# A change to a kernel

A Trainium2 kernel in Tile. Each change is traced through the code before it is run; then its result is given, and at the end why.

## The inputs

From the reference program:

~~~python
D_MODEL = 1024
BATCH = 1
SEQ = 512
DEPTH = 2
N_MIXERS = 3
MEM_LEN = 256
DA_HEADS = 8
DA_HEAD_DIM = 64
DA_QBLOCK = 128
ROPE_THETA = 10000.0
POOL_WINDOWS = (2, 4, 8, 16)
POOL_GROUPS = len(POOL_WINDOWS)
POOL_GROUP_DIM = D_MODEL // POOL_GROUPS
RET_HEADS = 4
RET_QK_DIM = D_MODEL // RET_HEADS
RET_V_DIM = 2 * RET_QK_DIM
RET_CHUNK = 128
XA_HEADS = 4
XA_HEAD_DIM = D_MODEL // XA_HEADS
D_FF = 2816
DEEPNORM_ALPHA = (2 * DEPTH) ** 0.25
DEEPNORM_BETA = (8 * DEPTH) ** -0.25
LN_EPS = 1e-5
N_DA = len(range(0, DEPTH, N_MIXERS))
N_POOL = len(range(1, DEPTH, N_MIXERS))
N_RET = len(range(2, DEPTH, N_MIXERS))
kernel_name = "hybrid_diffattn_pool_retention_deepnorm"
_drawn_inputs = setup_inputs
def setup_inputs(seed: int = 0) -> dict:
    key = jax.random.key(seed)
    ks = jax.random.split(key, 24)
    f32 = jnp.float32
    D, F = D_MODEL, D_FF
    nrm = lambda k, shape, std: jax.random.normal(k, shape, f32) * std
    x = nrm(ks[0], (BATCH, SEQ, D), 1.0)
    mem = nrm(ks[1], (BATCH, MEM_LEN, D), 1.0)
    offset = jax.random.randint(ks[2], (BATCH, 1), 0, 4096, dtype=jnp.int32)
    positions = (jnp.arange(SEQ, dtype=jnp.int32)[None, :] + offset).astype(jnp.int32)
    ffn_w_in = nrm(ks[3], (DEPTH, 2, D, 2 * F), D ** -0.5)
    ffn_w_out = nrm(ks[4], (DEPTH, 2, F, D), F ** -0.5 * DEEPNORM_BETA)
    ln_g = 1.0 + nrm(ks[5], (DEPTH, 4, D), 0.02)
    ln_b = nrm(ks[6], (DEPTH, 4, D), 0.02)
    da_w_qkv = nrm(ks[7], (N_DA, D, 3 * DA_HEADS * 2 * DA_HEAD_DIM), D ** -0.5)
    da_w_o = nrm(ks[8], (N_DA, DA_HEADS * 2 * DA_HEAD_DIM, D),
                 (DA_HEADS * 2 * DA_HEAD_DIM) ** -0.5 * DEEPNORM_BETA)
    da_lam_q = nrm(ks[9], (N_DA, 2, DA_HEAD_DIM), 0.1)
    da_lam_k = nrm(ks[10], (N_DA, 2, DA_HEAD_DIM), 0.1)
    da_subln_g = 1.0 + nrm(ks[11], (N_DA, 2 * DA_HEAD_DIM), 0.02)
    pool_w = nrm(ks[12], (N_POOL, POOL_GROUPS, POOL_GROUP_DIM, POOL_GROUP_DIM),
                 POOL_GROUP_DIM ** -0.5 * DEEPNORM_BETA)
    pool_b = nrm(ks[13], (N_POOL, POOL_GROUPS, POOL_GROUP_DIM), 0.02)
    pool_scale = 1.0 + nrm(ks[14], (N_POOL, D), 0.02)
    ret_w_qkvg = nrm(ks[15], (N_RET, D, 2 * RET_HEADS * RET_QK_DIM + 2 * RET_HEADS * RET_V_DIM),
                     D ** -0.5)
    ret_w_o = nrm(ks[16], (N_RET, RET_HEADS * RET_V_DIM, D),
                  (RET_HEADS * RET_V_DIM) ** -0.5 * DEEPNORM_BETA)
    xa_wq = nrm(ks[17], (DEPTH, D, D), D ** -0.5)
    xa_wkv = nrm(ks[18], (DEPTH, D, 2 * D), D ** -0.5)
    xa_wo = nrm(ks[19], (DEPTH, D, D), D ** -0.5 * DEEPNORM_BETA)
    return {"x": x, "mem": mem, "positions": positions,
            "ffn_w_in": ffn_w_in, "ffn_w_out": ffn_w_out, "ln_g": ln_g, "ln_b": ln_b,
            "da_w_qkv": da_w_qkv, "da_w_o": da_w_o, "da_lam_q": da_lam_q,
            "da_lam_k": da_lam_k, "da_subln_g": da_subln_g,
            "pool_w": pool_w, "pool_b": pool_b, "pool_scale": pool_scale,
            "ret_w_qkvg": ret_w_qkvg, "ret_w_o": ret_w_o,
            "xa_wq": xa_wq, "xa_wkv": xa_wkv, "xa_wo": xa_wo}
def setup_inputs(seed=0):
    import zlib
    import numpy as np
    out = dict(_drawn_inputs(seed))
    spreads = {}
    factors = {'da_lam_q': 8.0, 'da_subln_g': 23.537, 'pool_b': 4.029, 'pool_scale': 25.197}
    for name, (base, spread) in spreads.items():
        noise = np.random.default_rng([zlib.crc32(name.encode()), seed]).standard_normal(out[name].shape)
        drawn = base * np.exp(spread * noise) if base else spread * noise
        out[name] = __import__('jax').numpy.asarray(drawn.astype(out[name].dtype))
    for name, factor in factors.items():
        out[name] = (out[name] * factor).astype(out[name].dtype)
    return out
~~~

## The kernel

This version passes the check below. Parts that the changes do not touch are left out, as marked.

~~~python
import math
from contextlib import ExitStack, contextmanager, nullcontext
import numpy as np
import concourse.bass as bass
import concourse.tile as tile
from concourse import mybir
F32 = mybir.dt.float32
F32R = mybir.dt.float32r
I32 = mybir.dt.int32
AF = mybir.ActivationFunctionType
ALU = mybir.AluOpType
AX = mybir.AxisListType
PSUM = bass.MemoryType.PSUM
P = 128
D = 1024
S = 512
NT = S // P
KC = D // P
DFF = 2816
FC = DFF // P
DEPTH = 2
MEM = 256
ALPHA = (2 * DEPTH) ** 0.25
EPS = 1e-5
DA_H = 8
DA_DK = 64
XA_H = 4
WINDOWS = (2, 4, 8, 16)
LAM_INIT = 0.8 - 0.6 * math.exp(-0.3 * 0)
NEG = -float(2.0**100)
BAND = P + 16
V_FIRST, LEAD, GAP = 6, 6000, 900
W_SC, W_T, W_O, W_E = (1.1, 1.4, 1.8, 2.2), (0.5, 0.7, 0.9, 1.1), (0.4, 0.8, 0.6, 1.1), (0.6, 0.8)
LM, LT, LO, LS = 1, 2, 3, 5
HALVES = (slice(0, DA_DK), slice(DA_DK, P))
FFN_TURNS = (((0, 1, 2), ()), ((3, 4), (0, 1)), ((5, 6), (2, 3)), ((7, 8), (4, 5)), ((9, 10), (6, 7)))
FFN_LAST = (8, 9, 10)
GATES = {"xa": (1, 2)}
LAST = ((0, 0), (0, 1), (1, 0), (1, 1), (0, 2), (1, 2), (0, 3), (1, 3))
TURNS = ((1, 2), (0, 3))
APART, ROUND, LINE = 64, 512, 480
INV_FREQ_BITS = (
    0x3F800000, 0x3F3FF911, 0x3F0FF59A, 0x3ED7E89B, 0x3EA1E89B, 0x3E72D423, 0x3E361887, 0x3E088D77,
    0x3DCCCCCD, 0x3D99940D, 0x3D6655C2, 0x3D2CBA15, 0x3D0186E3, 0x3CC2434F, 0x3C91AD39, 0x3C5A7BF2,
    0x3C23D70A, 0x3BF5B9B0, 0x3BB8449C, 0x3B8A2E77, 0x3B4F3E38, 0x3B1B690D, 0x3AE91528, 0x3AAEC98E,
    0x3A83126F, 0x3A44948C, 0x3A136A16, 0x39DD1725, 0x39A5CB60, 0x3978A815, 0x393A7753, 0x390BD472,
)
def _two_pi_pieces():
    two_pi = 2.0 * math.pi
    pieces, rest = [], two_pi
    for bits in (11, 11, 11):
        e = math.floor(math.log2(abs(rest)))
        unit = 2.0 ** (e - bits + 1)
        c = math.floor(rest / unit) * unit
        pieces.append(c)
        rest -= c
    pieces.append(rest)
    return pieces
def shape_constants():
    p = np.arange(P)
    ident = np.eye(P, dtype=np.float32)
    mask = np.where(p[None, :] > p[:, None], np.float32(NEG), np.float32(0.0)).astype(np.float32)
    quarter, half, e = (p // 32) % 2, (p // 16) % 2, p % 16
    inv = np.array(INV_FREQ_BITS, dtype=np.uint32).view(np.float32)
    rope = np.stack([inv[quarter * 16 + e], np.where(half == 0, -1.0, 1.0)], axis=1).astype(np.float32)
    band = np.zeros((P, 4, 2, BAND), np.float32)
    t = np.arange(BAND)
    for g, w in enumerate(WINDOWS):
        for first in (0, 1):
            cnt = np.minimum(t + 1, w) if first else np.full(BAND, w)
            inside = (t[None, :] >= p[:, None]) & (t[None, :] - p[:, None] < w)
            band[:, g, first, :] = inside * (np.float32(1.0) / cnt.astype(np.float32))[None, :]
            band[:, g, first, :P] -= ident
    return {"ident": ident, "mask": mask, "rope": rope, "band": band}
WAIT = object()
def drain(units):
    for _ in units:
        pass
def few(units, n):
    for _ in range(n):
        next(units, None)
class Trunk:
    def __init__(self, tc, a, out, upto=8):
        self.tc, self.nc, self.a, self.out, self.upto = tc, tc.nc, a, out, upto
        self.side, self.late, self.gates = [], [], []
        self.ln_next_gb, self.kv_bufs = None, 8
    def warm(self, tile, bank, n):
        for _ in range(n):
            self.nc.tensor.matmul(bank, tile[:, :P], tile[:, P:], start=True, stop=True)
    def split(self, hi, lo, src):
        return (
            self.nc.scalar.copy(hi, src),
            self.nc.vector.tensor_sub(lo, src, hi.bitcast(F32)),
        )
    def split_scaled(self, hi, lo, src, scale):
        self.nc.scalar.activation(hi, src, AF.Copy, scale=scale)
        self.nc.vector.scalar_tensor_tensor(
            lo, src, scale, hi.bitcast(F32), ALU.mult, ALU.subtract
        )
    def act(self, tag, shape=(P, S), dtype=F32R):
        return self.phase[tag].tile(list(shape), dtype, tag=tag, name=tag, bufs=self.bufs[tag])
    def pair(self, tag, shape=(P, S)):
        return self.act(tag, shape), self.act(tag, shape)
    def pool(self, name, **k):
        return self.tc.tile_pool(name=name, bufs=1, reuse_waits="tile", **k)
    def pad(self, ctx, nbytes):
        if nbytes:
            pool = ctx.enter_context(self.pool("pad"))
            pool.tile([P, nbytes // 4], F32, tag="pad", name="pad")
    def to_x(self, ctx):
        self.pad(ctx, ROUND - APART)
    def to_w(self, ctx):
        self.pad(ctx, APART)
    @contextmanager
    def phase_pool(self, gain, spare, **bufs):
        self.gain, self.spare, self.bufs, self.phase = gain, spare, bufs, {}
        with ExitStack() as ctx:
            for t in bufs:
                if t == "_x":
                    self.to_x(ctx)
                else:
                    self.phase[t] = self.stage.get(t) or ctx.enter_context(self.pool(t))
            yield
    @contextmanager
    def stage_pools(self, w, raw, order):
        with ExitStack() as ctx:
            self.stage = {}
            for n in order:
                if n == "wh" == order[0]:
                    self.to_w(ctx)
                if n == "mem":
                    self.to_x(ctx)
                self.stage[n] = ctx.enter_context(self.pool(n))
            self.banks = {n: ctx.enter_context(self.pool(n, space=PSUM)) for n in ("px", "py", "yz")}
            self.w_bufs, self.raw_bufs, self.aux_turn = w, raw, 0
            yield
    def raw_tile(self, shape, tag="raw"):
        return self.stage[tag].tile([P] + list(shape), F32, tag=tag, name=tag, bufs=self.raw_bufs[tag])
    def mm(self, name):
        return self.mmp.tile([P, S], F32, tag="mm", name=name)
    def aux(self, name, tag=None):
        if tag is None:
            tag = list(self.banks)[self.aux_turn % 3]
            self.aux_turn += 1
        return self.banks[tag].tile([P, S], F32, tag=tag, name=name, bufs=2)
    def small(self, tag, shape=(P, 2)):
        return self.smallp.tile(list(shape), F32, tag=tag, name=tag)
    def tmp(self, tag, shape=(P, S)):
        return self.act(tag, shape, F32)
    def mm3(self, out, w, x, start, stop, again=False):
        mm = self.nc.tensor.matmul
        self.first_mm = mm(out, w[0], x[0], start=start, stop=False, skip_group_check=again)
        mm(out, w[0], x[1], start=False, stop=False, skip_group_check=again)
        self.last_mm = mm(out, w[1], x[0], start=False, stop=stop, skip_group_check=again)
        return 3 * max(107, out.shape[-1] * 0.42)
    def weave(self, main, side, gap, lead=0):
        self.clock, credit, weight = 0, -lead, 1.0
# ... lines 158 to 166 left out
        self.clock = float("inf")
        drain(side)
    def raw(self, shape, src):
        t = self.raw_tile(shape)
        self.nc.sync.dma_start(t, src)
        return t
    def raw_cols(self, w, c0, width=256):
        raw = self.raw_tile((8, 256))
        self.last_load = self.nc.sync.dma_start(
            raw[:, :, :width], w[:, c0 : c0 + width].rearrange("(k p) n -> p k n", p=P)
        )
        return raw
    def split_weights(self, hi, lo, src):
        if not self.gates:
            return self.split(hi, lo, src)
        gate = self.gates.pop(0)
        act, dve = self.turned if gate == NT and not self.late else self.ends[min(gate, NT - 1)]
        with self.tc.issue_after(act.ins):
            self.nc.scalar.copy(hi, src)
        with self.tc.issue_after(dve.ins):
            self.nc.vector.tensor_sub(lo, src, hi.bitcast(F32))
    def hl(self, shape):
        return (
            self.stage["wh"].tile(shape, F32R, tag="wh", name="wh", bufs=self.w_bufs),
            self.stage["wl"].tile(shape, F32R, tag="wl", name="wl", bufs=self.w_bufs),
        )
    def cols(self, raw, j):
        w = self.hl([P, 8, P])
        self.split_weights(w[0], w[1], raw[:, :, j * P : (j + 1) * P])
        return w
    def raw_heads(self, w, c0):
        raw = self.raw_tile((2, KC, P))
        for j in range(2):
            c = c0 + j * P
            self.nc.sync.dma_start(raw[:, j], w[:, c : c + P].rearrange("(k p) n -> p k n", p=P))
        return raw
    def cols_rope(self, raw, j, wait=False):
        nc = self.nc
        w = self.hl([P, 8, P])
        src = raw[:, j].rearrange("p k (m h q e) -> p (k m) q h e", m=2, h=2, q=2)
        hi, lo = (t.rearrange("p k (m q h e) -> p (k m) q h e", m=2, q=2, h=2) for t in w)
        nc.scalar.copy(hi, src)
        with self.tc.issue_after(self.turned[1].ins) if wait else nullcontext():
            for q in range(2):
                self.last_low = nc.vector.tensor_sub(
                    lo[:, :, q], src[:, :, q], hi[:, :, q].bitcast(F32)
                )
        return w
    def wide(self, raw):
        got = []
        for j in range(0, 8, 4):
            t = self.hl([P, 4, 256])
            self.split_weights(t[0], t[1], raw[:, j : j + 4])
            got += [(t[0][:, i], t[1][:, i]) for i in range(4)]
        return got
    def rows(self, w, k0, kn, c0, homes=None):
        got = []
        for k in range(0, kn, 4):
# ... lines 225 to 240 left out
    def xs(self, k, t0=0, t1=S):
        h, j = divmod(k, 4)
        return self.xh[h][:, j, t0:t1], self.xl[h][:, j, t0:t1]
    def project(self, out, w, parts=((0, S),)):
        for t0, t1 in parts:
            for k in range(KC):
                yield self.mm3(
                    out[:, t0:t1],
                    (w[0][:, k], w[1][:, k]),
                    self.xs(k, t0, t1),
                    start=k == 0,
                    stop=k == KC - 1,
                )
    def load_gains(self, layer, i):
        got = [self.tmp(tag, (P, D)) for tag in self.gain]
        for t, n in zip(got, ("ln_g", "ln_b")):
            self.nc.sync.dma_start(t, self.a[n][layer, i][None].to_broadcast([P, D]))
        return got
    def begin_ln(self, layer, i, scale):
# ... lines 260 to 265 left out
        self.ln_sums = [
            self.smallp.tile([P, 2], F32, tag=f"sums{t}", name="sums", bufs=1) for t in range(NT)
# ... lines 268 to 272 left out
    def ln_add(self, t, half, scale, ps):
        X = self.X[t][:, half * S : (half + 1) * S]
        self.nc.vector.scalar_tensor_tensor(
            X, X, scale, ps, ALU.mult, ALU.add, accum_out=self.ln_sums[t][:, half : half + 1]
        )
# ... lines 278 to 291 left out
        nc.scalar.activation(var, var, AF.Copy, scale=1.0 / D, bias=EPS * self.ln_scale**2)
# ... lines 293 to 305 left out
    def last_summed(self, c0, ps):
# ... lines 307 to 314 left out
        nc.vector.scalar_tensor_tensor(x, x, 1.0, ps, ALU.mult, ALU.add, accum_out=e["s"][:, k : k + 1])
# ... lines 316 to 339 left out
        last = nc.vector.scalar_tensor_tensor(e["c"], e["d"], e["m0"], e["c"], ALU.mult, ALU.add)
# ... lines 341 to 345 left out
        for y, c in zip(self.end_y, halves):
            nc.vector.scalar_tensor_tensor(X[:, c], y, e["var"], b[:, c], ALU.mult, ALU.add)
            nc.sync.dma_start(self.out[(NT - 1) * P :, c], X[:, c])
    def summed(self, half, t, scale, ps):
        self.ln_add(t, half, scale, ps)
        if self.late and (half, t) in TURNS:
            self.turn_late(len(self.late) - 1)
        if half:
            self.ln_token(t)
    def turn_late(self, wait=0):
        while self.late[wait:]:
            t = self.late.pop(0)
            for half in range(2):
                self.turn(t, half)
    def new_xt(self):
        self.xh = [self.xtp.tile([P, 4, S], F32R, tag="xh", name="xh") for _ in range(2)]
        self.xl = [self.xtp.tile([P, 4, S], F32R, tag="xl", name="xl") for _ in range(2)]
        self.factors = self.factor_views()
    def turn(self, t, half, tag="px"):
        bank = tag if "ra" in self.stage else self.turn_banks and self.turn_banks[half]
        pt = self.aux("pt", bank).rearrange("p (c n) -> p c n", c=4)
# ... lines 367 to 377 left out
    def queue_behind(self, ins, first):
        info = mybir.DependencyInfo(mybir.DependencyClass.NoSync, mybir.DependencyReason.DATA)
        self.tc.add_manual_dep(ins.ins, first.ins.name, info, reason="queue_behind")
    def behind(self):
        return self.tc.issue_after(self.last_mm.ins)
    @contextmanager
    def after(self, group):
        with ExitStack() as ctx:
            for i in group:
                ctx.enter_context(self.tc.issue_after(i.ins))
            yield
    def transpose4(self, pt, blocks):
        self.turns = [self.nc.tensor.transpose(pt[:, j], b, self.ident) for j, b in enumerate(blocks)]
        self.last_turn = self.turns[-1]
    def to_tokens(self, parts, w, k0, kn, first, last, scale, homes=(None, None), ready=None):
        nc = self.nc
        ws, sums = [None, None], []
        self.sum_begins, self.sum_ends = [], []
        ready = ready or kn
        for n, (half, t) in enumerate(LAST if last else sorted(LAST)):
            c = slice(half * S, (half + 1) * S)
            if t == 0:
                ws[half] = self.rows(w, k0, kn, half * S, homes[half])
            def some(ps, t, ks):
                o = slice(t * P, (t + 1) * P)
                for k in ks:
                    h = parts[k]
                    ns = self.mm3(ps, (h[0][:, o], h[1][:, o]), ws[half][k], k == 0, k == kn - 1, ready < kn)
                    if k == 0:
                        self.sum_begins.append(self.first_mm)
                    yield ns
            if n == 0 and ready < kn:
                out_turns = self.turns
                for tok in range(2):
                    sums.append(self.mm("ps"))
                    yield from some(sums[tok], tok, range(ready - tok))
                for turn in out_turns:
                    self.queue_behind(turn, self.last_mm)
                yield from some(sums[1], 1, (ready - 1,))
            if n < len(sums):
                ps = sums[n]
                yield from some(ps, t, range(ready, kn))
            else:
                ps = self.mm("ps")
                yield from some(ps, t, range(kn))
            self.sum_ends.append(self.last_mm)
            if last:
                self.summed(half, t, scale if first else 1.0, ps)
            else:
                X = self.X[t][:, c]
                nc.vector.scalar_tensor_tensor(
                    X, X, scale if first else 1.0, ps, ALU.mult, ALU.add
                )
    def ffn(self, layer, j, ln, beside=()):
# ... lines 432 to 435 left out
        downs = {i: self.down(d, w_out, 2.0 * ALPHA if i == 1 else 1.0) for i, (_, d) in enumerate(FFN_TURNS) if d}
        def start(turn):
            ups = FFN_TURNS[turn][0]
            early = (2, 1, 1) if turn == 0 else (0, 0)
            rest = self.load_rest.pop if turn == 0 and at_start else lambda: lambda: None
            got = [self.up(w_in, u, lane, early[lane], rest() if lane == 0 else None) for lane, u in enumerate(ups)]
            for lane, g in enumerate(got):
                next(g)
                if lane == 1:
                    rest()()
            if turn > 1:
                next(downs[turn])
            return got + [downs[i] for i in downs if i == turn]
# ... lines 449 to 483 left out
        for turn in range(n):
# ... lines 485 to 513 left out
    def factor_views(self):
        views = [t.rearrange("p a (b n) -> p (a b) n", n=2 * P) for t in self.xh + self.xl]
        got = [v[:, i : i + 4] for v in views for i in (0, 4)]
        return list(zip(got[:4], got[4:]))
    def factor_tiles(self):
        new = lambda: [self.act("xe", (P, 4, 2 * P)) for _ in range(3)]
        return self.factor_views() + list(zip(new(), new()))
    def second_factors(self):
# ... lines 522 to 524 left out
        def sums():
            for r, (hi, lo) in zip((a11, a12), F):
                nc.vector.tensor_tensor(r, hi.bitcast(F32), lo.bitcast(F32), ALU.add)
        if self.begins is None:
            with self.tc.issue_after(self.second_split[1].ins):
                sums()
        def part(i, x, o=slice(0, H)):
            return self.split(F[i][0][:, :, o], F[i][1][:, :, o], x)
        for t in (2, 3):
# ... lines 534 to 564 left out
        def source(row, col):
            c0 = (col - 1) * DFF + u * H
            return w[(row - 1) * S : row * S, c0 : c0 + H].rearrange("(k p) n -> p k n", p=P)
        def load(tag, *block):
            t = self.raw_tile((4, H), tag)
            self.last_load = nc.sync.dma_start(t, source(*block))
            return t
        def more(t, *block):
            nc.gpsimd.dma_start(t, source(*block), accum_op=ALU.add)
        def operand(raw, *behind):
            v = self.hl([P, 4, H])
            with self.after([act for act, _ in behind]):
                hi = nc.scalar.copy(v[0], raw)
            with self.after([dve for _, dve in behind]):
                lo = nc.vector.tensor_sub(v[1], raw, v[0].bitcast(F32))
            splits.append((hi, lo))
            return v
        def product(ps, v, a, start=False, passes=False):
            if passes or between and start and a == 0:
                by_passes(ps, v, a)
                return
            x = self.factors[a]
            for j in range(2):
                o = slice(j * P, (j + 1) * P)
                for k in range(4):
                    self.mm3(
                        ps[:, j], (v[0][:, k, o], v[1][:, k, o]), (x[0][:, k], x[1][:, k]),
                        start and j == k == 0, j == 1 and k == 3, True,
                    )
        def by_passes(ps, v, a, which=range(3)):
            x = self.factors[a]
            halves = [(n, i, l) for n in range(8) for i, l in ((0, 0), (0, 1))]
            for group in ([halves[:8], halves[8:], [(n, 1, 0) for n in range(8)]][w] for w in which):
                for n, i, l in group:
                    j, k = divmod(n, 4)
                    self.last_mm = nc.tensor.matmul(
                        ps[:, j], v[i][:, k, j * P : (j + 1) * P], x[l][:, k],
                        start=n == i == l == 0, stop=n == 7 and i == 1, skip_group_check=True,
                    )
        bank = lambda t: t.rearrange("p (j n) -> p j n", j=2)
# ... lines 605 to 612 left out
        rc = load("rc", 2, 1)
# ... lines 614 to 715 left out
    def down(self, pairs, w, scale):
        nc = self.nc
        r0 = pairs[0] * 2 * P
        rows = w[r0 : r0 + 4 * P].rearrange("(k c p) n -> p c k n", c=2, p=P)
        def load(i, c, half):
            t = self.tmp(f"b{i}", (P, 2, S))
            nc.sync.dma_start(t, rows[:, c - 1, :, (half - 1) * S : half * S])
            return t
# ... lines 724 to 726 left out
        def operand(raw):
            t = self.hl([P, 2, S])
            self.split(t[0], t[1], raw)
            return [(t[0][:, i], t[1][:, i]) for i in range(2)]
        def more(t, x):
            nc.vector.tensor_tensor(t, t, x, ALU.add)
        def product(ps, b, a, ws, start=False):
            o = slice(b * P, (b + 1) * P)
            for k in range(2):
                h, l = hs[k][a]
                self.mm3(ps, (h[:, o], l[:, o]), ws[k], start and k == 0, k == 1, not start)
        started = set()
        def add(ps, t, half):
            X = self.X[t][:, half * S : (half + 1) * S]
            by = 1.0 if (t, half) in started else scale
            started.add((t, half))
            op = ALU.subtract if half else ALU.add
            nc.vector.scalar_tensor_tensor(X, X, by, ps, ALU.mult, op)
        B = range(2)
# ... lines 746 to 789 left out
    def plain_down(self, w, layer, j, ln, beside):
        tiles = [[self.raw_tile((2, S), t) for t in ("ra", "ra", "rc")]]
        tiles.append([self.tmp(t, (P, 2, S)) for t in ("b4", "b3", "b2")])
# ... lines 793 to 798 left out
        def operand(half, k):
# ... lines 800 to 811 left out
            ws[half].append([[x[:, c] for c in range(2)] for x in v])
        def product(ps, half, t, k, n=slice(0, S)):
            o = slice(t * P, (t + 1) * P)
            for c in range(2):
                h = [x[:, c, o] for x in self.seven_of[FFN_LAST[k]]]
                self.mm3(ps, h, [x[c][:, n] for x in ws[half][k]], k == c == 0, k == 2 and c == 1)
        operand(0, 0)
        yield
        sums = []
# ... lines 821 to 857 left out
    def rope_tables(self):
# ... lines 859 to 864 left out
        V = nc.vector
# ... lines 866 to 869 left out
        M = float(1.5 * 2**23)
        def rounded(dst, src, by):
            V.tensor_scalar(dst, src, float(np.float32(by)), M, ALU.mult, ALU.add)
            yield
            V.tensor_scalar(dst, dst, M, None, ALU.subtract)
            yield
        def less(m, c):
            V.scalar_tensor_tensor(r, m, -c, r, ALU.mult, ALU.add)
# ... lines 878 to 896 left out
        pi = float(np.nextafter(np.float32(math.pi), np.float32(0.0)))
        V.tensor_scalar(r, r, pi, -pi, ALU.min, ALU.max)
        yield
        nc.scalar.activation(Sn, r, AF.Sin, scale=self.rope[:, 1:2])
        V.scalar_tensor_tensor(k, r, -1.0, r, ALU.mult, ALU.max)
        yield
# ... lines 903 to 905 left out
    def lam(self):
        nc = self.nc
        lq = self.tmp("p", (P, 2, DA_DK))
        lk = self.tmp("p", (P, 2, DA_DK))
        nc.sync.dma_start(lq, self.a["da_lam_q"][0][None].to_broadcast([P, 2, DA_DK]))
        nc.sync.dma_start(lk, self.a["da_lam_k"][0][None].to_broadcast([P, 2, DA_DK]))
        nc.vector.tensor_tensor(lq, lq, lk, ALU.mult)
        d = self.ropep.tile([P, 2], F32, name="lam_d")
        nc.vector.tensor_reduce(d, lq, AX.X, ALU.add)
        nc.scalar.activation(d, d, AF.Exp)
        n = self.ropep.tile([P, 1], F32, name="nlam")
        nc.vector.tensor_sub(n, d[:, 0:1], d[:, 1:2])
        nc.vector.tensor_scalar(n, n, LAM_INIT, -1.0, ALU.add, ALU.mult)
        return n
    def da_values(self, h, vs):
        raw = self.raw_cols(self.a["da_w_qkv"][0], 2 * D + h * P)
        ws = self.wide(raw)
        for t in range(0, NT, 2):
            ps = self.mm("v").rearrange("p (t n) -> p t n", t=2)
            for i in range(2):
                o = (t + i) * P
                for k in range(KC):
                    yield self.mm3(ps[:, i], self.xs(k, o, o + P), ws[k], k == 0, k == KC - 1)
            self.turn_late()
            v = self.act("v", (P, 2, 2, 2, P))
            ps = ps.rearrange("p t (h n) -> p t h n", h=2)
            self.split(v[:, :, :, 0], v[:, :, :, 1], ps)
            vs += [v[:, i] for i in range(2)]
    def da_rope(self, ps):
        nc = self.nc
        t1, t2 = self.tmp("rt"), self.tmp("rt")
        nc.vector.stream_shuffle(t2, ps, [(i + 16) % 32 for i in range(32)])
        nc.vector.tensor_tensor(t1, ps, self.ropeC, ALU.mult)
        nc.gpsimd.tensor_tensor(t2, t2, self.ropeS, ALU.mult)
        nc.vector.tensor_tensor(t1, t1, t2, ALU.add)
        return t1
    def da_query(self, ps):
        q = self.pair("qk")
        self.split_scaled(q[0], q[1], self.da_rope(ps), DA_DK**-0.5)
        return q
    def da_key(self, ps):
        k, t = self.pair("qk"), self.da_rope(ps)
        apart = self.keys_apart[len(self.heads) % 2]
        self.split(k[0], k[1], t)
        for whole, part in zip(k, apart):
            for m, rows in enumerate(HALVES):
                self.nc.scalar.copy(part[rows, m], whole[rows, : 2 * P].bitcast(F32))
        return k, apart
    def da_scores(self, st, i):
        nc = self.nc
        q, k, n = st["q"], st["k"], (i + 1) * P
        qi, kn = slice(i * P, n), slice(0, n)
        mx, rc, cf = self.small("mx"), self.small("rc", (P, 1)), self.small("cf", (P, 1))
        sm = st["sm"][:, i]
        mm, terms = nc.tensor.matmul, ((0, 0), (1, 0), (0, 1))
        if i < 2:
            both = self.aux("sc")[:, : 2 * n].rearrange("p (m n) -> p m n", m=2)
            sc = [both[:, m] for m in range(2)]
            for a, b in terms:
                mm(both, q[a][:, qi], k[1][b][:, :, kn], start=a == b, stop=b == 1)
        else:
            sc = [self.aux("sc")[:, :n] for m in range(2)]
            for a, b in terms:
                for m, rows in enumerate(HALVES):
                    mm(sc[m], q[a][rows, qi], k[0][b][rows, kn], start=a == b, stop=b == 1)
        p = [self.tmp("p")[:, :n] for m in range(2)]
        with self.tc.high_priority():
            for m in range(2):
                least = mx[:, m : m + 1]
                nc.vector.tensor_tensor_reduce(
                    p[m], sc[m], self.mask[:, S - n :], -1.0, -NEG, ALU.add, ALU.min, least
                )
                nc.scalar.activation(
                    p[m], p[m], AF.Exp, bias=least, scale=-1.0, accum_out=sm[:, m : m + 1]
                )
        st["m", i] = p, sm, rc, cf
    def da_mix(self, st, i):
        nc = self.nc
        p, sm, rc, cf = st.pop(("m", i))
        nc.vector.reciprocal(rc, sm[:, 1:2])
        nc.vector.scalar_tensor_tensor(cf, sm[:, 0:1], self.nlam, rc, ALU.mult, ALU.mult)
        nc.vector.scalar_tensor_tensor(p[0], p[1], cf, p[0], ALU.mult, ALU.add)
        st["p", i] = p[0]
    def da_turn(self, st, i):
        pt = self.aux("pt").rearrange("p (c n) -> p c n", c=NT)
        p = st.pop(("p", i))
        self.transpose4(pt, [p[:, j * P : (j + 1) * P] for j in range(i + 1)])
        a = self.pair("a", (P, NT, P))
        with self.tc.high_priority():
            self.split(a[0][:, : i + 1], a[1][:, : i + 1], pt[:, : i + 1])
        st["a", i] = a
    def da_out(self, st, i):
        nc = self.nc
        if i == 0:
            st["o"], st["sq"] = self.tmp("o", (P, NT, P)), self.small("sq", (P, NT))
        if i % 2 == 0:
            st["po"] = self.aux("po").rearrange("p (i s e) -> p i s e", i=2, s=2)
        a, o, po, mm = st.pop(("a", i)), st["o"], st["po"], nc.tensor.matmul
        for j in range(i + 1):
            v = st["v"][j][:, st["h"] % 2]
            mm(po[:, i % 2], a[0][:, j], v, start=j == 0, stop=False)
            mm(po[:, i % 2, 0], a[1][:, j], v[:, 0], start=False, stop=j == i)
        if i % 2 == 0:
            return
        o2 = o[:, i - 1 : i + 1]
        with self.tc.high_priority():
            nc.scalar.copy(o2, po[:, :, 1])
            nc.vector.tensor_tensor(o2, o2, po[:, :, 0], ALU.add)
        sq = st["sq"]
        for i in range(i - 1, i + 1):
            nc.scalar.activation(
                po[:, 0, 0], o[:, i], AF.Square, scale=float(P**-0.5), accum_out=sq[:, i : i + 1]
            )
        if i < NT - 1:
            return
        f, G, s0 = self.small("f", (P, NT)), nc.gpsimd, st["sm"][:, :, 0]
        G.tensor_scalar(f, s0, EPS, None, ALU.mult)
        G.tensor_tensor(f, f, s0, ALU.mult)
        G.tensor_tensor(f, f, sq, ALU.add)
        G.tensor_tensor(f, f, self.mhalf, ALU.pow)
        st["f"] = f
    def da_scale(self, st):
        o, f = st["o"], st["f"]
        for i in range(NT):
            if st["h"] == DA_H - 1 and i % 2:
                self.nc.vector.tensor_scalar(o[:, i], o[:, i], f[:, i : i + 1], None, ALU.mult)
            else:
                self.nc.scalar.activation(o[:, i], o[:, i], AF.Copy, scale=f[:, i : i + 1])
    def da_turn_out(self, st):
        pt, o = self.aux("pt"), st.pop("o")
        self.transpose4(pt.rearrange("p (c n) -> p c n", c=NT), [o[:, i] for i in range(NT)])
        hi, lo = self.pair("oT")
        self.split_scaled(hi, lo, pt, self.subg)
        return hi, lo
    def da_main(self):
        w, w_o = self.a["da_w_qkv"][0], self.a["da_w_o"][0]
        self.turn_late(1)
        for n in range(0, DA_H, 2):
            vs = []
            if n < V_FIRST:
                yield from self.da_values(n, vs)
            rq, rk = self.raw_heads(w, n * P), self.raw_heads(w, D + n * P)
            for h in range(n, n + 2):
                q = self.mm("q")
                ws = self.cols_rope(rq, h % 2, h == 0)
                yield from self.project(q, ws)
                q = self.da_query(q)
                k = self.mm("k")
                ws = self.cols_rope(rk, h % 2, h == 0)
                if h == 0:
                    with self.tc.issue_after(self.last_low.ins):
                        self.nlam = self.lam()
                yield from self.project(k, ws)
                k = self.da_key(k)
                sm = self.small("sd", (P, NT, 2))
                self.heads.append((self.clock, {"h": h, "q": q, "k": k, "v": vs, "sm": sm}))
            if not vs:
                yield from self.da_values(n, vs)
        yield from self.to_tokens(self.oT[:4], w_o, 0, 4, True, False, ALPHA)
    def da_side(self):
        n = DA_H * NT
        for s in range(n + LS + 2):
            h, i = divmod(s, NT)
            if s < n:
                while h >= len(self.heads) or self.clock < self.heads[h][0] + LEAD:
                    yield WAIT
                self.da_scores(self.heads[h][1], i)
                yield W_SC[i]
            h, i = divmod(s - LM, NT)
            if 0 <= s - LM < n:
                self.da_mix(self.heads[h][1], i)
            h, i = divmod(s - LT, NT)
            if 0 <= s - LT < n:
                self.da_turn(self.heads[h][1], i)
                yield W_T[i]
            h, i = divmod(s - LO, NT)
            if 0 <= s - LO < n:
                while len(self.heads[h][1]["v"]) < NT:
                    yield WAIT
                self.da_out(self.heads[h][1], i)
                yield W_O[i]
            h, i = divmod(s - LS, NT)
            if 0 <= s - LS < n and i == NT - 1:
                self.da_scale(self.heads[h][1])
                yield W_E[0]
            h, i = divmod(s - LS - 1, NT)
            if 0 <= s - LS - 1 < n and i == NT - 1:
                self.oT[h] = self.da_turn_out(self.heads[h][1])
                yield W_E[1]
    def diff_attention(self, layer, ln):
        self.keys_apart = [self.pair("low", (P, 2, 2 * P)) for i in range(2)]
        for pair in self.keys_apart:
            for t in pair:
                for m, rows in enumerate(HALVES):
                    self.nc.gpsimd.memset(t[rows, 1 - m].bitcast(F32), 0.0)
        self.mask = self.act("mask", (P, S), mybir.dt.bfloat16)
        self.nc.gpsimd.memset(self.mask[:, : S - P], 0.0)
        self.nc.gpsimd.tensor_copy(self.mask[:, S - P :], self.maskr)
        self.heads, self.oT = [], [None] * DA_H
        self.weave(self.da_main(), self.da_side(), GAP)
        self.begin_ln(layer, ln, 1.0)
        home = lambda tag: lambda: self.pair(tag)
        homes = [[home("qk")] * 4, [home("low"), home("low"), home("p"), home("p")]]
        self.turn_banks = "px", "py"
        drain(self.to_tokens(self.oT[4:], self.a["da_w_o"][0], 4, 4, False, True, ALPHA, homes, 3))
    def pool_bands(self):
        nc, L = self.nc, self.layerp
        braw = self.tmp("hb", (P, 4, 2, BAND))
        nc.sync.dma_start(braw, self.a["band"])
        self.bandh, self.bandf = (L.tile([P, 4, BAND], F32R, name=n) for n in ("bandh", "bandf"))
        self.bandl = L.tile([P, 4, 16], F32R, name="bandl")
        nc.scalar.copy(self.bandh, braw[:, :, 0])
        nc.scalar.copy(self.bandf, braw[:, :, 1])
        nc.vector.tensor_sub(
            self.bandl, braw[:, :, 1, :16], self.bandf[:, :, :16].bitcast(F32)
        )
    def pool_loads(self):
        nc = self.nc
        w = self.a["pool_w"][0].rearrange("g k n -> (g k) n")
        self.pool_w = self.tmp("pw", (P, KC, 256))
        nc.sync.dma_start(self.pool_w, w.rearrange("(k p) n -> p k n", p=P))
    def pool_bias(self):
        nc = self.nc
        rows, self.pool_rows = self.a["pool_b"].rearrange("l g c -> l (g c)"), []
        for half in range(2):
            c = slice(half * S, (half + 1) * S)
            sc, bs = self.tmp("p"), self.tmp("p")
            nc.sync.dma_start(sc, self.a["pool_scale"][:, c].to_broadcast([P, S]))
            nc.sync.dma_start(bs, rows[:, c].to_broadcast([P, S]))
            nc.scalar.mul(bs, bs, 1.0 / ALPHA)
            nc.gpsimd.tensor_tensor(bs, bs, sc, ALU.mult)
            self.pool_rows.append((sc, bs))
    def pool_weights(self):
        nc = self.nc
        for half, (sc, bs) in enumerate(self.pool_rows):
            for g in range(2):
                r = self.pool_w[:, 4 * half + 2 * g : 4 * half + 2 * g + 2]
                f = sc[:, None, g * 256 : (g + 1) * 256].to_broadcast([P, 2, 256])
                nc.vector.tensor_tensor(r, r, f, ALU.mult)
        for t in range(NT):
            for half, (sc, bs) in enumerate(self.pool_rows):
                x = self.X[t][:, half * S : (half + 1) * S]
                nc.gpsimd.tensor_tensor(x, x, bs, ALU.add)
    def pool_mixer(self, layer, ln):
        nc = self.nc
# ... lines 1151 to 1153 left out
        for t in range(NT):
            for half in range(2):
                j = 2 * (t % 2) + half
                x = self.xh[t // 2][:, j], self.xl[t // 2][:, j]
                self.x_split = self.split(x[0], x[1], self.X[t][:, half * S : (half + 1) * S])
                xs[half].append(x)
        pooled = []
        mm = nc.tensor.matmul
# ... lines 1162 to 1205 left out
    def load_memory(self, tag=None):
# ... lines 1207 to 1213 left out
        else:
            t = self.xtp.tile([P, 2, 2, S], F32, tag="xh", name="memraw")
# ... lines 1216 to 1219 left out
        mem = lambda c, n: home(c).tile([P, 2, MEM], F32R, name=f"mem{c}{n}")
        tiles = {c: (mem(c, "h"), mem(c, "l")) for c in chunks}
# ... lines 1222 to 1245 left out
        if tag and LINE < 480:
            self.stage["mem"].tile([P, (480 - LINE) // 4], F32, name="mempad")
    def xa_kv(self, w, h):
        kt = self.keys.pop(0) if self.keys else (yield from self.xa_k(w, h))
        return kt, (yield from self.xa_v(w, h))
    def xa_k(self, w, h, raw=None, then=None, turn=True):
        rk = raw or self.raw_cols(w, h * 256)
        ps = self.mm("pk").rearrange("p (c n) -> p c n", c=2)
# ... lines 1254 to 1268 left out
    def kv_tiles(self, shape):
        return tuple(
            self.kvp.tile(list(shape), F32R, tag="kv", name="kv", bufs=self.kv_bufs) for _ in range(2)
        )
    def xa_v(self, w, h, raw=None):
        wv = self.wide(raw or self.raw_cols(w, D + h * 256))
        ps = self.mm("pv").rearrange("p (m n) -> p m n", m=2)
# ... lines 1276 to 1285 left out
    def xa_head(self, qs, kt, v):
        nc = self.nc
        pT = [self.pair("pT") for _ in range(2)]
        ps = []
# ... lines 1290 to 1320 left out
        for c in range(2):
# ... lines 1322 to 1328 left out
            yield
    def early_kv(self, layer, ln, heads, raws):
        w, keys = self.a["xa_wkv"][layer], {}
        def load_more():
            keys[1] = self.raw_cols(w, 256)
            with self.tc.issue_after(self.last_load.ins):
                self.pool_loads()
                self.ln_next_gb = self.load_gains(layer, ln)
        for h in range(heads):
            kt = yield from self.xa_k(w, h, keys.get(h, raws[0]), load_more if h == 0 else None)
            self.kv.append((kt, (yield from self.xa_v(w, h, raws[1] if h == 0 else None))))
        self.keys.append((yield from self.xa_k(w, heads, turn=False)))
# ... lines 1341 to 1363 left out
    def xa_side(self):
        for h in range(XA_H):
            while h >= len(self.heads) or self.clock < self.heads[h][0] + 3000:
                yield WAIT
            yield from self.xa_head(*self.heads[h][1])
    def cross_attention(self, layer, ln):
        bufs = dict(q=8, oT=10, gb=2)
# ... lines 1371 to 1386 left out
    def xa(self, layer, ln):
        self.heads, self.oT = [], []
        self.weave(self.xa_main(layer), self.xa_side(), 2500)
        self.begin_ln(layer, ln, 1.0)
        kv = lambda: self.kv_tiles((P, S))
        homes = [[lambda: self.pair("q")] * 4, [kv] * 4]
        drain(self.to_tokens(self.oT[4:], self.a["xa_wo"][layer], 4, 4, False, True, ALPHA, homes))
    def run(self):
        tc, nc, a = self.tc, self.nc, self.a
        with ExitStack() as ctx:
            pool = lambda name, bufs, **k: ctx.enter_context(tc.tile_pool(name=name, bufs=bufs, **k))
            self.constp = pool("const", 1)
            self.tokp = pool("tok", 1)
            self.smallp = pool("small", 4)
            self.pad(ctx, (LINE - 160) % ROUND)
            self.xtp = pool("xt", 2)
            self.mmp = pool("mm", 2, space=PSUM)
            c = lambda shape, name, dt=F32: self.constp.tile(shape, dt, name=name)
            self.X = [self.tokp.tile([P, D], F32, name=f"X{t}") for t in range(NT)]
            def load_x(t, c=slice(0, D)):
                return nc.sync.dma_start(self.X[t][:, c], a["x"][0, t * P : (t + 1) * P, c])
            self.ident = c([P, P], "ident")
            nc.sync.dma_start(self.ident, a["ident"])
            load_half = lambda half: [load_x(t, slice(half * S, (half + 1) * S)) for t in range(2)]
            first = load_half(0)
            def second_half():
                info = mybir.DependencyInfo(mybir.DependencyClass.Sync, mybir.DependencyReason.DATA)
                self.tc.add_manual_dep(load_half(1)[0].ins, first[0].ins.name, info, reason="second_half")
            self.load_rest = [lambda: (load_x(2), load_x(3)), second_half]
            self.mhalf = c([P, NT], "mhalf")
            nc.gpsimd.memset(self.mhalf, -0.5)
            self.new_xt()
            self.last_mm = self.begins = self.turn_banks = None
            self.late, self.ln_next = list(range(NT)), "ffn"
            stages = (self.ffn_first, self.mixer, self.cross_attention, self.ffn_second)
            for i in range(self.upto):
                layer, ln = divmod(i, 4)
                stages[ln](layer, ln)
    def side_pool(self, name):
        self.side.append(self.pool(name, side="right"))
        return self.side[-1].__enter__()
    def close_side(self):
        self.side.pop().__exit__(None, None, None)
    def ffn_pools(self):
        return self.stage_pools(4, dict(ra=4, rc=3), ("wh", "wl", "ra", "rc"))
    def other_pools(self, order=("wh", "wl", "raw")):
        return self.stage_pools(5, dict(raw=2), order)
    def ffn_phase(self, **more):
        bufs = dict(b1=1, b3=1, b2=1, b4=1, _x=0, xe=6, hb=4, sp=4, ha=4, sr=1, hr=3)
        return self.phase_pool(("hr", "sr"), "sp", **bufs, **more)
    def ffn_first(self, layer, ln):
        with self.ffn_pools():
            if layer == 0:
                self.ropep = self.side_pool("rope")
                with self.ffn_phase():
                    self.ffn(layer, 0, ln, self.da_constants())
            else:
                self.layerp = self.side_pool("pool")
                with self.ffn_phase():
                    self.ffn(layer, 0, ln)
    def ffn_second(self, layer, ln):
        with self.ffn_pools(), self.ffn_phase():
            self.ffn(layer, 1, ln)
    def mixer(self, layer, ln):
        if layer == 0:
            bufs = dict(low=4, rt=2, a=4, p=6, o=2, qk=8, _x=0, v=4, oT=11, mask=1)
            with self.other_pools(), self.phase_pool(("v", "v"), "rt", **bufs):
                self.diff_attention(layer, ln)
            self.close_side()
        else:
            self.later = ExitStack()
            self.later.enter_context(self.stage_pools(4, dict(raw=2), ("wh", "wl", "mem", "p", "raw")))
            self.to_w(self.later)
            self.kvp = self.later.enter_context(self.pool("kv"))
            bufs = dict(p=4, pw=1, gb=2, _x=0, pooled=16, sq=1)
            with self.phase_pool(("gb", "gb"), "sq", **bufs):
                side = self.pool_mixer(layer, ln)
                with self.tc.high_priority():
                    self.load_memory()
                w = self.a["xa_wkv"][layer]
                raws = [self.raw_cols(w, c) for c in (0, D)]
                self.pool_bias()
                next(side)
                self.kv, self.keys, self.kv_bufs = [], [], 10
                self.weave(self.early_kv(layer, ln, 2, raws), side, 850, 8500)
            self.close_side()
    def da_constants(self):
        nc, a = self.nc, self.a
        c = lambda shape, name, dt=F32: self.ropep.tile(shape, dt, name=name)
# ... lines 1476 to 1480 left out
        with self.tc.issue_after(self.last_load.ins):
            nc.sync.dma_start(m, a["mask"])
            nc.sync.dma_start(self.subg, a["da_subln_g"].rearrange("a p -> p a"))
        yield
# ... lines 1485 to 1488 left out
_INS = [
# ... lines 1490 to 1493 left out
def kernel(**inputs):
# ... lines 1495 to 1500 left out
    for name, a in given.items():
        a = np.ascontiguousarray(a)
        arrays[f"in_{name}_dram"] = a
        aps[name] = nc.dram_tensor(
            f"in_{name}_dram", a.shape, mybir.dt.from_np(a.dtype), kind="ExternalInput"
        ).ap()
    out = nc.dram_tensor("out_0_dram", (1, S, D), F32, kind="ExternalOutput").ap()
# ... lines 1508 to 1512 left out
~~~

## The check

Each version is built for the chip and then run in the instruction-level simulator with its race detector on. The run must end, and the outputs must be finite and agree with the reference within bounds. A version can fail by a data race, a semaphore race, a deadlock, NaN or inf, wrong values, a read of memory that it has not written, or a refusal by the build. The simulator fills memory that was never written with NaN and refuses most reads of bytes that still belong to an earlier tile. Tile gives a tile its slot at its first write; tiles of one tag take their slots in the order in which the code first writes them, while other ready work may be reordered; a deadlock over slots is found when the kernel is built. The race detector takes semaphore waits and drains, with what follows from them, as order. Queue order serves between TensorE's matmuls and transposes, except in the row-tile case below; on another engine it does not order a compute instruction's write after an earlier compute instruction's read, whatever the distance. It also counts as data races, when nothing orders them, two engines on one PSUM bank and 32-partition quadrant, reads included; two matmuls from different row tiles of one tiling mode into one bank and quadrant; and two Pool instructions in which different Q7 cores both read or both write the same 16 partitions, the cores being counted from each operand's start partition. A wait on an engine's compute instruction covers its earlier compute instructions. Most reads of SBUF or PSUM bytes last written under another tensor's name are refused, padding included.

## Change 1, to the kernel above

~~~diff
--- before.py
+++ after.py
@@ -30,8 +30,18 @@
 NEG = -float(2.0**100)
 BAND = P + 16
 V_FIRST, LEAD, GAP = 6, 6000, 900
-W_SC, W_T, W_O, W_E = (1.1, 1.4, 1.8, 2.2), (0.5, 0.7, 0.9, 1.1), (0.4, 0.8, 0.6, 1.1), (0.6, 0.8)
-LM, LT, LO, LS = 1, 2, 3, 5
+W = dict(
+    scores=2.0,
+    turn=(1.0, 1.0, 1.2, 1.5),
+    out=(0.6, 0.8, 1.2, 2.0),
+    scale=0.8,
+    last=0.8,
+)
+STEPS = (
+    ("mix", 1), ("mix", 0), ("mix", 2), ("turn", 0), ("mix", 3), ("turn", 1),
+    ("out", 0), ("turn", 2), ("out", 1), ("turn", 3), ("out", 2), ("out", 3),
+)
+SC_ORDER = (1, 0, 2, 3)
 HALVES = (slice(0, DA_DK), slice(DA_DK, P))
 FFN_TURNS = (((0, 1, 2), ()), ((3, 4), (0, 1)), ((5, 6), (2, 3)), ((7, 8), (4, 5)), ((9, 10), (6, 7)))
 FFN_LAST = (8, 9, 10)
@@ -944,41 +954,40 @@
         self.split_scaled(q[0], q[1], self.da_rope(ps), DA_DK**-0.5)
         return q
     def da_key(self, ps):
-        k, t = self.pair("qk"), self.da_rope(ps)
-        apart = self.keys_apart[len(self.heads) % 2]
-        self.split(k[0], k[1], t)
-        for whole, part in zip(k, apart):
-            for m, rows in enumerate(HALVES):
-                self.nc.scalar.copy(part[rows, m], whole[rows, : 2 * P].bitcast(F32))
-        return k, apart
-    def da_scores(self, st, i):
+        k = self.pair("qk")
+        self.split(k[0], k[1], self.da_rope(ps))
+        return k
+    def da_scores(self, st):
         nc = self.nc
-        q, k, n = st["q"], st["k"], (i + 1) * P
-        qi, kn = slice(i * P, n), slice(0, n)
-        mx, rc, cf = self.small("mx"), self.small("rc", (P, 1)), self.small("cf", (P, 1))
-        sm = st["sm"][:, i]
-        mm, terms = nc.tensor.matmul, ((0, 0), (1, 0), (0, 1))
-        if i < 2:
-            both = self.aux("sc")[:, : 2 * n].rearrange("p (m n) -> p m n", m=2)
-            sc = [both[:, m] for m in range(2)]
-            for a, b in terms:
-                mm(both, q[a][:, qi], k[1][b][:, :, kn], start=a == b, stop=b == 1)
-        else:
-            sc = [self.aux("sc")[:, :n] for m in range(2)]
+        q, k, mm, terms = st["q"], st["k"], self.nc.tensor.matmul, ((0, 0), (1, 0), (0, 1))
+        one = self.aux("sc").rearrange("p (m n) -> p m n", m=2)
+        two, three = ([self.aux("sc") for m in range(2)] for i in range(2))
+        banks = {
+            0: [t[:, 3 * P :] for t in two],
+            1: [one[:, m] for m in range(2)],
+            2: [t[:, : 3 * P] for t in two],
+            3: three,
+        }
+        for i in SC_ORDER:
+            qi, kn = slice(i * P, (i + 1) * P), slice(0, (i + 1) * P)
             for a, b in terms:
                 for m, rows in enumerate(HALVES):
-                    mm(sc[m], q[a][rows, qi], k[0][b][rows, kn], start=a == b, stop=b == 1)
-        p = [self.tmp("p")[:, :n] for m in range(2)]
-        with self.tc.high_priority():
-            for m in range(2):
-                least = mx[:, m : m + 1]
-                nc.vector.tensor_tensor_reduce(
-                    p[m], sc[m], self.mask[:, S - n :], -1.0, -NEG, ALU.add, ALU.min, least
-                )
-                nc.scalar.activation(
-                    p[m], p[m], AF.Exp, bias=least, scale=-1.0, accum_out=sm[:, m : m + 1]
-                )
-        st["m", i] = p, sm, rc, cf
+                    mm(banks[i][m], q[a][rows, qi], k[b][rows, kn], start=a == b, stop=b == 1)
+        for i in SC_ORDER:
+            n = (i + 1) * P
+            mx, rc, cf = self.small("mx"), self.small("rc", (P, 1)), self.small("cf", (P, 1))
+            sm = st["sm"][:, i]
+            p = [self.tmp("p")[:, :n] for m in range(2)]
+            with self.tc.high_priority():
+                for m in range(2):
+                    least = mx[:, m : m + 1]
+                    nc.vector.tensor_tensor_reduce(
+                        p[m], banks[i][m], self.mask[:, S - n :], -1.0, -NEG, ALU.add, ALU.min, least
+                    )
+                    nc.scalar.activation(
+                        p[m], p[m], AF.Exp, bias=least, scale=-1.0, accum_out=sm[:, m : m + 1]
+                    )
+            st["m", i] = p, sm, rc, cf
     def da_mix(self, st, i):
         nc = self.nc
         p, sm, rc, cf = st.pop(("m", i))
@@ -1063,41 +1072,27 @@
                 yield from self.da_values(n, vs)
         yield from self.to_tokens(self.oT[:4], w_o, 0, 4, True, False, ALPHA)
     def da_side(self):
-        n = DA_H * NT
-        for s in range(n + LS + 2):
-            h, i = divmod(s, NT)
-            if s < n:
-                while h >= len(self.heads) or self.clock < self.heads[h][0] + LEAD:
-                    yield WAIT
-                self.da_scores(self.heads[h][1], i)
-                yield W_SC[i]
-            h, i = divmod(s - LM, NT)
-            if 0 <= s - LM < n:
-                self.da_mix(self.heads[h][1], i)
-            h, i = divmod(s - LT, NT)
-            if 0 <= s - LT < n:
-                self.da_turn(self.heads[h][1], i)
-                yield W_T[i]
-            h, i = divmod(s - LO, NT)
-            if 0 <= s - LO < n:
-                while len(self.heads[h][1]["v"]) < NT:
-                    yield WAIT
-                self.da_out(self.heads[h][1], i)
-                yield W_O[i]
-            h, i = divmod(s - LS, NT)
-            if 0 <= s - LS < n and i == NT - 1:
-                self.da_scale(self.heads[h][1])
-                yield W_E[0]
-            h, i = divmod(s - LS - 1, NT)
-            if 0 <= s - LS - 1 < n and i == NT - 1:
-                self.oT[h] = self.da_turn_out(self.heads[h][1])
-                yield W_E[1]
+        for h in range(DA_H):
+            while h >= len(self.heads) or self.clock < self.heads[h][0] + LEAD:
+                yield WAIT
+            st = self.heads[h][1]
+            self.da_scores(st)
+            yield W["scores"]
+            if h:
+                self.oT[h - 1] = self.da_turn_out(self.heads[h - 1][1])
+                yield W["last"]
+            for step, i in STEPS:
+                if step == "out":
+                    while len(st["v"]) < NT:
+                        yield WAIT
+                getattr(self, "da_" + step)(st, i)
+                if step != "mix":
+                    yield W[step][i]
+            self.da_scale(st)
+            yield W["scale"]
+        self.oT[h] = self.da_turn_out(st)
+        yield W["last"]
     def diff_attention(self, layer, ln):
-        self.keys_apart = [self.pair("low", (P, 2, 2 * P)) for i in range(2)]
-        for pair in self.keys_apart:
-            for t in pair:
-                for m, rows in enumerate(HALVES):
-                    self.nc.gpsimd.memset(t[rows, 1 - m].bitcast(F32), 0.0)
         self.mask = self.act("mask", (P, S), mybir.dt.bfloat16)
         self.nc.gpsimd.memset(self.mask[:, : S - P], 0.0)
         self.nc.gpsimd.tensor_copy(self.mask[:, S - P :], self.maskr)
@@ -1449,7 +1444,7 @@
             self.ffn(layer, 1, ln)
     def mixer(self, layer, ln):
         if layer == 0:
-            bufs = dict(low=4, rt=2, a=4, p=6, o=2, qk=8, _x=0, v=4, oT=11, mask=1)
+            bufs = dict(low=4, rt=2, a=4, p=8, o=2, qk=8, _x=0, v=4, oT=11, mask=1)
             with self.other_pools(), self.phase_pool(("v", "v"), "rt", **bufs):
                 self.diff_attention(layer, ln)
             self.close_side()
~~~

### Trace

1. The hunks, in order.
- Constants: `W_SC…LS` give way to `W`, `STEPS` and `SC_ORDER = (1, 0, 2, 3)`; these set trace order and weave weights.
- `da_key`: the zero-padded `apart` copies go; it returns the `qk` pair alone, so `st["k"]` is `(hi, lo)`.
- `da_scores`: all four query blocks in one call; five `aux("sc")` PSUM tiles (`one`, `two`×2, `three`×2); every score matmul takes 64 rows from `HALVES`; eight `p` tiles and four each of `mx`, `rc`, `cf`.
- `da_side`: one head at a time; `da_turn_out` of head h−1 follows the scores of head h.
- `diff_attention`: `keys_apart` and its Pool memsets on tag `low` go.
- `mixer`: `p=6` becomes `p=8`.

2. Which bank does each score land in? `aux` returns a `[P, S]` fp32 tile: 512 × 4 = 2048 bytes per partition, one whole bank. The tag is `list(self.banks)[self.aux_turn % 3]`. With turn a at entry, `one` takes tag a, `two` takes a+1 and a+2, `three` takes a+3 = a and a+4 = a+1. Each tag has `bufs=2`, so tag a holds `one` and `three[0]`, tag a+1 holds `two[0]` and `three[1]`, tag a+2 holds `two[1]`. Five of the six aux banks are live; with `mm` at 2 the total stays at 8.
- i=1: `one[:, m]`, columns 0–255 for m=0 and 256–511 for m=1, both in one bank.
- i=0: `two[m][:, 384:512]`; i=2: `two[m][:, 0:384]`; i=3: `three[m]`, 512 columns.
The widths 256, 128, 384 and 512 match `kn` for i = 1, 0, 2, 3.

3. Which row tiles write `one`? The line is `mm(banks[i][m], q[a][rows, qi], k[b][rows, kn], start=a == b, stop=b == 1)`, with `rows` 0:64 for m=0 and 64:128 for m=1. The Trainium skill, "TensorE: Matmul & The Clock Gate", states that the row of the tile position comes from the partition where the operands start, and that matmuls in distinct row groups run concurrently. So m=0 and m=1 are two row tiles with K=64 each. `qi` is 128 wide, so each output covers partitions 0–127, all four quadrants.
For i=1, first in `SC_ORDER`, head 0 issues six matmuls:
- (0,0) m=0 → columns 0–255, start; (0,0) m=1 → columns 256–511, start
- (1,0) m=0, then (1,0) m=1
- (0,1) m=0, stop; (0,1) m=1, stop
Does anything order the first two? They are neighbours on TensorE, with no wait between them in the printed loop. The Trainium skill, "PSUM — Partial Sum Buffer", states that different row tiles cannot use one bank at the same time, that software must synchronise them, and that a different address in the same bank and quadrant still collides. The check excludes queue order across row tiles and counts two such matmuls into one bank and quadrant as a data race. The removed code avoided this pair: for `i < 2` it issued `mm(both, q[a][:, qi], k[1][b][:, :, kn], …)` with all 128 rows against zero-padded keys, and for the larger blocks it gave each m its own `self.aux("sc")`. The new code has a race on bank `one`, on the second score matmul of head 0, on every schedule.

4. The same six matmuls and the written-bits. The same PSUM page states that a starting matmul clears the bits of the whole bank on the quadrants it writes. The start of m=1 clears the bits that the start of m=0 set on columns 0–255. Then (1,0) m=0 finds them clear and overwrites: the q_hi·k_hi term is lost for map 0, queries 128–255, and only the two small cross terms remain. Map 1 accumulates correctly. This is a second fault, wrong values. The call passes no `skip_group_check`; the printed lines do not show whether the builder refuses two open groups in a bank, so the forecast does not rest on it.

5. Do i=0 and i=2 clash in `two[m]`? Each `two[m]` is written only with `HALVES[m]`, one row tile, so queue order serves. The i=0 group ends with its (0,1) matmul before the i=2 start; that start clears bits, not data, so columns 384–511 survive until the `tensor_tensor_reduce` of i=0. All 24 matmuls are traced before any read, so the VectorE reads are ordered behind the writes to their tile. The same holds for `three[m]`. These four banks are sound.

6. PSUM slots after the scores. `da_side` makes 12 aux calls per head from h=1 on: 5 scores, 1 `da_turn_out`, 4 `pt`, 2 `po` (at i=0 and i=2). Head 0 makes 11. For h≥1, `da_turn_out` takes tag a+2, whose second slot is free. After it, in `STEPS` order: turn0 a, turn1 a+1, po(0) a+2, turn2 a, turn3 a+1, po(2) a+2. Each waits on a tile whose readers were traced earlier: score tiles are read inside `da_scores`, `pt` by its `split`, po(0) by out 1, which precedes out 2. No cycle forms here.

7. SBUF slots.
- `p`: four blocks × 2 = 8 tiles live, equal to `p=8`. `lam` uses two `p` tiles earlier and its reduce frees them. Head h+1's eight wait on `da_mix` and `da_turn` of head h, traced before.
- `mx`, `rc`, `cf`: four each against `pool("small", 4)`; `rc` and `cf` are first written in mix order 1, 0, 2, 3.
- `a=4`, two tiles per turn: turn0 and turn1 fill four slots, out0 frees two before turn2, out1 before turn3. The count closes exactly.
- `o=2`: `o` of head h−1 is read by `da_turn_out` before out0 of head h.
- Growth is 2 × 2048 = 4096 bytes per partition; the total cannot be formed, since tile shapes in `rows` and elsewhere are left out.

8. Removed blocks and moved reads. `k[b][rows, kn]` reads bytes that `split(k[0], k[1], …)` writes over all 128 partitions and 512 columns, under the `qk` name. Tag `low` is still used by `homes` through `self.pair("low")`; its writers sit in `rows`, partly left out. The mask memset and copy remain and write disjoint columns. `da_out` runs in order 0, 1, 2, 3, so `o`, `sq` and `po` exist before use. `self.oT[:4]` is sliced at the end of `da_main`; whether `oT[3]` is set by then depends on `weave`, partly left out.

9. Weighing. The race of step 3 is certain: two K=64 row tiles write bank `one` back to back, and it is met at the first scores of head 0, before any output is compared. The overwrite of step 4 is a second fault and comes later. Steps 5 to 8 add no fault from printed lines. A builder refusal over groups or space is possible but unseen. The forecast is a data race on a PSUM bank.

Verdict before the run: it fails with a data race (chance of passing: 3 in 100).

### Result

The version failed with a data race.

~~~text
PsumBankConflict: PSUM bank conflict (core 0): PE WRITE(sc_4114) and the earlier PE WRITE(sc_4114) both use PSUM bank 5, partitions 0-31, and nothing orders them: the earlier instruction is PE instruction #2602 and engine PE is only synchronized with PE instructions through #2568. PSUM collision: two Tensor Engine matmuls from different row tiles (stationary operands at SBUF partitions 0 and 64, tiling mode 64x128) write the same PSUM bank quadrant (partitions 0-127 and 0-127) without ordering. The PE array runs different row tiles of one tiling mode concurrently; on trn2 this is NRT error 1004 (PSUM_COLLISION) at 4 or more fp32 columns per matmul and silently wrong sums at 1-2 columns.
Prior Instruction I-4119 :  PE Matmult wait:S[Activation_49]>=239 out=[dt.float32@sc_4114_set:[[512, 128], [1, 256]]] in=[dt.float32r@qk_4048_set:[[512, 64], [1, 256]], dt.float32r@qk_3997_set+128:[[512, 64], [1, 128]]] start_tensor_calc=True stop_tensor_calc=False tile_size=(64, 128) tile_position=(0, 0) 
Current Instruction I-4120 :  PE Matmult out=[dt.float32@sc_4114_set+256:[[512, 128], [1, 256]]] in=[dt.float32r@qk_4048_set+32768:[[512, 64], [1, 256]], dt.float32r@qk_3997_set+32896:[[512, 64], [1, 128]]] start_tensor_calc=True stop_tensor_calc=False tile_size=(64, 128) tile_position=(64, 0) 
~~~

## Trying a fix

Step 3 named it: I-4119 and I-4120 are block 1's opening pair, stationary operands at partitions 0 and 64, both in `sc_4114`, the tile `one`. Each map needs its own bank; that also cures step 4's cleared bits.

~~~diff
--- before.py
+++ after.py
@@ -961,9 +961,8 @@
         nc = self.nc
         q, k, mm, terms = st["q"], st["k"], self.nc.tensor.matmul, ((0, 0), (1, 0), (0, 1))
-        one = self.aux("sc").rearrange("p (m n) -> p m n", m=2)
-        two, three = ([self.aux("sc") for m in range(2)] for i in range(2))
+        one, two, three = ([self.aux("sc") for m in range(2)] for i in range(3))
         banks = {
             0: [t[:, 3 * P :] for t in two],
-            1: [one[:, m] for m in range(2)],
+            1: [t[:, : 2 * P] for t in one],
             2: [t[:, : 3 * P] for t in two],
             3: three,
~~~

Six score tiles now fill the six aux slots, two per tag, and every bank receives one row tile only. The next `pt` needs a freed slot, but all score readers are traced inside `da_scores` before it, so no slot cycle should form. PSUM stays at eight banks and SBUF use is unchanged; the failing version was already built. The remaining risk is a later race or wrong value that the first stop hid. Chance of passing: 88 in 100.

The patched version passed the check.

The run confirms the cure in the simulator (the patched version was not run on a chip): each score bank is written by one row tile, block 1 keeps its 64-row matmuls, and nothing of the change is undone. What goes is the spare aux slot: `da_turn_out` found one free after five score tiles, and after six it waits for the readers of a score tile.

## Why change 1 failed

The rule that decides the case is in the message and in the Trainium skill, "PSUM — Partial Sum Buffer": different row tiles may not write one bank and quadrant at once, even at disjoint columns, and software must order them. Before the change, blocks with `i < 2` shared a bank too, but one 128-row matmul per term, `mm(both, …)` against zero-padded keys, wrote both maps. A chip would be harmed: at 256 columns per matmul, message and page both give error 1004.

The trace in hindsight. Step 3 decided it and holds: it named the pair in the message. The message does not name the head; head 0 is likely. The result settles two doubts: the build refused neither the two open groups (step 4) nor the space for `p=8` (step 7). The overwrite of step 4 was not reached; the patched version lacks it, since each m starts in its own bank. Step 6 counted 12 aux calls per head from h=1 on; with six score tiles there are 13, and the build found no deadlock over slots. Step 8 rested on left-out lines (`rows`, `weave`); the patched version differs only in `da_scores` and cleared them in the simulator.

To carry over. When a change makes matmuls take operands that start at different partitions, list the PSUM bank and quadrants each one writes: two row tiles of one tiling mode that write the same quadrants need separate banks, or a wait or an explicit drain between them, and disjoint columns of one bank do not suffice. Check also that a `start` does not fall in a bank and quadrant where another accumulation group is still open.
